# A change to a kernel

A Trainium2 kernel in raw Bass. Each change is traced through the code before it is run; then its result is given, and at the end why.

## The inputs

From the reference program:

~~~python
D_MODEL = 1024
BATCH = 1
SEQ = 512
DEPTH = 2
CTX_LEN = 256
GRID_W = 64
EPS = 1e-6
A_HEADS = 4
A_QK_DIM = 64
A_V_DIM = 2 * A_QK_DIM
A_WIDTH = A_HEADS * A_V_DIM
ROPE_FREQS = A_QK_DIM // 4
ROPE_BASE = 10000.0
Q_BLOCK = 128
B_WIDTH = D_MODEL - A_WIDTH
B_GROUPS = 4
B_GROUP_CH = B_WIDTH // B_GROUPS
B_CHUNK = 128
EV_IN = 3 * A_WIDTH + 2 * B_WIDTH
EV_SPLITS = [A_WIDTH, 2 * A_WIDTH, 3 * A_WIDTH, 3 * A_WIDTH + B_WIDTH]
CONV_WIDTH = 31
N_KEYS = 128
N_EXPERTS = N_KEYS * N_KEYS
PEER_HEADS = 8
PEER_KEY_DIM = 128
PEER_TOPK = 16
PEER_TOKEN_BLOCK = 128
N_EVEN = (DEPTH + 1) // 2
N_ODD = DEPTH // 2
kernel_name = "hybrid_diffattn_gmlp_conformer_peer_dit"
_drawn_inputs = setup_inputs
def setup_inputs(seed: int = 0) -> dict:
    key = jax.random.key(seed)
    ks = iter(jax.random.split(key, 32))
    def nrm(shape, scale):
        return jax.random.normal(next(ks), shape, jnp.float32) * scale
    D = D_MODEL
    return {
        'x': nrm((BATCH, SEQ, D), 1.0),
        'c': nrm((BATCH, D), 1.0),
        'ctx': nrm((BATCH, CTX_LEN, D), 1.0),
        'c_ctx': nrm((D,), 1.0),
        'ada_w': nrm((DEPTH, D, 6 * D), D ** -0.5),
        'ada_b': nrm((DEPTH, 6 * D), 0.02),
        'ev_w_in': nrm((N_EVEN, D, EV_IN), D ** -0.5),
        'ev_w_out': nrm((N_EVEN, A_WIDTH + B_WIDTH, D), (A_WIDTH + B_WIDTH) ** -0.5),
        'ev_q_gain': 1.0 + nrm((N_EVEN, A_QK_DIM), 0.05),
        'ev_k_gain': 1.0 + nrm((N_EVEN, A_QK_DIM), 0.05),
        'ev_lam': nrm((N_EVEN, 4, A_QK_DIM), 0.1),
        'ev_subln_g': 1.0 + nrm((N_EVEN, A_V_DIM), 0.05),
        'ev_vnorm_g': 1.0 + nrm((N_EVEN, B_WIDTH), 0.05),
        'ev_vnorm_b': nrm((N_EVEN, B_WIDTH), 0.02),
        'ev_sgu_w': nrm((N_EVEN, B_GROUPS, B_CHUNK, B_CHUNK), B_CHUNK ** -0.5),
        'ev_sgu_b': 1.0 + nrm((N_EVEN, B_GROUPS, B_CHUNK), 0.05),
        'od_pw1_w': nrm((N_ODD, D, 2 * D), D ** -0.5),
        'od_pw1_b': nrm((N_ODD, 2 * D), 0.02),
        'od_dw_w': nrm((N_ODD, CONV_WIDTH, D), CONV_WIDTH ** -0.5),
        'od_dw_b': nrm((N_ODD, D), 0.02),
        'od_ln_g': 1.0 + nrm((N_ODD, D), 0.05),
        'od_ln_b': nrm((N_ODD, D), 0.02),
        'od_pw2_w': nrm((N_ODD, D, D), D ** -0.5),
        'od_pw2_b': nrm((N_ODD, D), 0.02),
        'peer_wq': nrm((DEPTH, D, PEER_HEADS * 2 * PEER_KEY_DIM), D ** -0.5),
        'peer_keys': nrm((DEPTH, PEER_HEADS, 2, N_KEYS, PEER_KEY_DIM), PEER_KEY_DIM ** -0.5),
        'peer_down': nrm((DEPTH, N_EXPERTS, D), D ** -0.5),
        'peer_up': nrm((DEPTH, N_EXPERTS, D), PEER_HEADS ** -0.5),
    }
def setup_inputs(seed=0):
    import zlib
    import numpy as np
    out = dict(_drawn_inputs(seed))
    spreads = {}
    factors = {'ev_q_gain': 4.748,
     'ev_k_gain': 4.454,
     'ev_vnorm_b': 3.445,
     'od_pw1_b': 6.762,
     'od_dw_b': 4.88,
     'od_ln_g': 3.077,
     'od_ln_b': 6.589,
     'od_pw2_b': 4.6}
    for name, (base, spread) in spreads.items():
        noise = np.random.default_rng([zlib.crc32(name.encode()), seed]).standard_normal(out[name].shape)
        drawn = base * np.exp(spread * noise) if base else spread * noise
        out[name] = __import__('jax').numpy.asarray(drawn.astype(out[name].dtype))
    for name, factor in factors.items():
        out[name] = (out[name] * factor).astype(out[name].dtype)
    return out
~~~

## The kernel

This version passes the check below. Parts that the changes do not touch are left out, as marked.

~~~python
from contextlib import ExitStack
import numpy as np
import concourse.bass as bass
from concourse import mybir
F32 = mybir.dt.float32
U32 = mybir.dt.uint32
ALU = mybir.AluOpType
ACT = mybir.ActivationFunctionType
AX = mybir.AxisListType
P = 128
D = 1024
KD = D // P
SEQ = 512
CTX = 256
NB = SEQ // P
NT = (SEQ + CTX) // P
LAYERS = 2
EPS = 1e-6
COLS = 512
# ... lines 20 to 36 left out
HALF = P // 2
FREED = 4
ADA_CH = [0, 12]
Q_CH, K_CH, V_CH, U_CH, VG_CH = 24, 25, 26, 27, 28
# ... lines 41 to 46 left out
SH1, SC1, G1, SH2, SC2, G2 = range(6)
class Tile:
    def __init__(self, bank, frees_before, full_after):
        self.bank, self.frees_before, self.full_after = bank, frees_before, full_after
class Chunk:
    def __init__(self, source, buf, landed, cols):
        self.source, self.buf, self.landed, self.cols, self.last_use = source, buf, landed, cols, None
class Stage:
    def __init__(self, kind, layer=None, b=None, name=None, tiles=None, which=None, src=None, dest=None, out_t=None,
                 mods=None, parts=None, first=None, last=None, cost=(0,)):
        self.kind, self.layer, self.b, self.name, self.tiles, self.which = kind, layer, b, name, tiles, which
        self.src, self.dest, self.out_t, self.mods, self.parts = src, dest, out_t, mods, parts
        self.first, self.last = first, last
        self.cost = cost
class Plan:
# ... lines 62 to 74 stand in the diff
    def tile(self, parts=1, early=False):
        d = self.DUOS if early else self.n % self.DUOS
        self.n += not early
        t = Tile(d, self.uses[d], [self.fulls[d] + i + 1 for i in range(parts)])
        self.uses[d] += 1
        self.fulls[d] += parts
# ... lines 81 to 87 stand in the diff
        return c
    def used(self, chunk, tile, part):
        chunk.last_use = (tile.bank, tile.full_after[part])
    def take(self, name, k=1):
        before = self.counts.get(name, 0)
        self.counts[name] = before + k
        return before
# ... lines 95 to 107 stand in the diff
        s = Stage("side_ada", parts=[], cost=(1,) * (4 * len(sections) + 5))
        for layer, sec in sections:
            chunks = [self.chunk(ADA_CH[layer] + 2 * sec + j, early=True) for j in range(2)]
# ... lines 111 to 113 left out
            s.parts.append((layer, sec, chunks, self.tile(2, early=True), sec in (G1, G2) and layer == 0))
# ... lines 115 to 117 left out
    def gate_row(self, layer, sec):
        s = Stage("gate_row", layer=layer, which=sec, cost=(2,))
        s.tile = self.tile()
        s.mods = self.mod_counts[layer, sec]
# ... lines 122 to 132 stand in the diff
        s.x_updates = self.so_far("x_updated")
        s.topk_before = self.so_far("topk_ready")
        s.mod = max(self.mod_counts[mods], self.mod_counts[mods[0], mods[1] + 1])
        s.std = self.take("std_ready")
        s.h = self.take("h_ready")
        s.ht = self.take("ht_ready")
        s.tile = self.tile()
        if dest:
# ... lines 141 to 148 stand in the diff
        for n in range(len(tiles) + 1):
            if n < len(tiles):
                s.proj[n] = self.tile()
            if n:
                s.turn[n - 1] = self.tile()
            if n < len(tiles) and beside:
                beside.proj[n] = self.tile()
# ... lines 156 to 162 left out
    def keys_and_values(self, tiles):
        v = Stage("values", tiles=tiles, cost=(3.6, 3.6) * len(tiles))
        v.proj = [None] * len(tiles)
        k = self.heads("k", tiles, K_CH, v)
        v.chunk = self.chunk(V_CH)
# ... lines 168 to 175 stand in the diff
        self.used(s.u, s.ut, 0)
        self.used(s.vg, s.vt, 0)
        s.u_ready = self.take("u_ready")
        s.var = self.take("var_ready")
        s.std = self.take("std_ready")
        s.vn = self.take("vn_ready")
        return s
    def attend(self, b):
        s = Stage("attend", b=b, cost=(8,) + (8, 2) * (HEADS - 1) + (2, 2, 4))
        s.qkt, s.v = self.so_far("qkt_ready"), self.so_far("v_ready")
        s.score, s.turn, s.out = [None] * HEADS, [None] * HEADS, [None] * HEADS
        s.score[0] = [self.tile(2), self.tile(2)]
        for h in range(HEADS):
            if h + 1 < HEADS:
                s.score[h + 1] = [self.tile(2), self.tile(2)]
            s.turn[h], s.out[h] = self.tile(), self.tile()
        s.max = self.take("max_ready", 2 * HEADS)
        s.exp = self.take("exp_ready", 2 * HEADS)
        s.mix = self.take("probs_ready", HEADS)
        s.pt = self.take("probst_ready", HEADS)
        s.o = self.take("o_ready", HEADS)
        s.ss = self.take("o_summed")
        s.std = self.take("std_ready")
        s.cat = self.take("cat_ready")
        return s
    def project(self, b, which):
        s = Stage("project", b=b, which=which, cost=(3, 3.6, 3.6, 3.6, 4) if which == "even" else (5, 3.6, 3.6, 4))
        s.rows = self.so_far("row_ready")
        if which == "even":
            s.cat = self.so_far("cat_ready")
            s.turn = self.tile()
        s.chunks = [self.chunk((OUT_CH if which == "even" else PW2_CH) + j) for j in range(2)]
        s.left_before = self.so_far("left_ready")
        s.left = self.take("left_ready") if which == "even" else None
        s.tile = self.tile(2)
        for j in range(2):
            self.used(s.chunks[j], s.tile, j)
        s.x = self.take("x_updated")
        return s
    def conv_in(self, b):
        s = Stage("conv_in", b=b, cost=(3.8,) * 16)
        s.ht = self.so_far("ht_ready")
        s.chunks = [self.chunk(PW1_CH + j) for j in (2, 0, 3, 1)]
# ... lines 219 to 231 left out
        s.left = self.take("left_ready")
        return s
    def select(self, layer, b):
        s = Stage("select", layer=layer, b=b, cost=(4.2,) * 4 + (3,) + SELECT_COST * 2)
        s.ht = self.so_far("ht_ready")
        s.chunks, s.keys, s.q, s.s = [], [], [], []
        for half in range(2):
# ... lines 239 to 241 left out
            s.q.append(self.tile(2))
            for j in range(2):
                self.used(wq[j], s.q[half], j)
            s.s.append(self.tile(2))
# ... lines 246 to 265 left out
    def beside(self, layer, b, makers, begun=()):
        phases = list(begun) + phases_of(makers)
        weight = [s.cost[n] + 1.0 for s, n in phases]
        total, spent, at = sum(weight), 0.0, 0
# ... lines 270 to 281 left out
    def later(self):
        order, held, single = [], [], False
        for s, phase in self.order:
            if s.kind == "gather" and s.last - s.first > 1:
                order += [item for items in held for item in items] + [(s, phase)]
                held = []
# ... lines 288 to 303 left out
def phases_of(makers):
    stages = [make() for make in makers]
    phases = [(s, n) for s in stages for n in range(len(s.cost))]
    for late, n, after, m in (("heads", 2, "gating", 1), ("gating", 4, "attend", 0)):
        moved = [item for item in phases if (item[0].kind, item[1]) == (late, n)]
        if moved:
            phases.remove(moved[0])
            at = [(s.kind, k) for s, k in phases].index((after, m))
# ... lines 312 to 322 left out
def make_plan():
    p = Plan()
# ... lines 325 to 330 stand in the diff
        return [lambda: p.norm(("x", b), None, ("pair", 0), (1, SH1)), lambda: p.norm(("x", b + 1), None, ("pair", 1), (1, SH1)),
                lambda: p.conv_in(b)]
# ... lines 333 to 339 stand in the diff
    kv = [item for n in range(NT) for item in ((k, 2 * n), (k, 2 * n + 1), (v, 2 * n), (v, 2 * n + 1))] + [(k, 2 * NT)]
    first_block = phases_of(even(0))
# ... lines 342 to 354 left out
def trunk_kernel(nc, A, out):
    plan = make_plan()
    with ExitStack() as ctx:
        def sb(name, shape, dt=F32):
            return ctx.enter_context(nc.sbuf_tensor(name, shape, dt))
        def sem(name):
            return ctx.enter_context(nc.semaphore(name))
        x = sb("x", [P, NB, D])
        mod = sb("mod", [P, LAYERS, 6, KD])
        ctx_mod = sb("ctx_mod", [P, 2, KD])
# ... lines 365 to 368 left out
        h2 = sb("h2", [P, 2, D])
        kept = sb("kept", [P, 6144])
        weights = sb("weights", [P, Plan.BUFS, KD, COLS])
        arena = sb("arena", [P, 8192])
        ident = sb("ident", [P, P])
# ... lines 374 to 377 left out
        cond = sb("cond", [P, 2, KD])
        cond_silu = sb("cond_silu", [P, 2, KD])
# ... lines 380 to 408 left out
        ident_half = sb("ident_half", [P, HALF])
        diag = sb("diag", [P, RING, HALF])
        psum = ctx.enter_context(nc.psum_tensor("psum", [P, 4, 2 * COLS], F32))
        ffn_out = psum[:, 3, :]
        store = ring[:].rearrange("p s n -> p (s n)")
# ... lines 414 to 420 stand in the diff
        z_t = kept[:, 0:KD * ZW].rearrange("p (k t) -> p k t", k=KD)
        def at(start, n):
# ... lines 423 to 429 stand in the diff
        qk_raw, qk_sq, qk_rot = at(2560, 512), at(3072, 512), at(3584, 512)
        u_tile, vn_tile = at(4096, 512), at(4608, 512)
# ... lines 432 to 448 left out
        cn_t = at(7168, 1024).rearrange("p (k n) -> p k n", k=KD)
        params = sem("params_landed")
# ... lines 451 to 462 stand in the diff
            "z_ready", "conv_done", "cn_ready", "pq_ready", "scores_ready", "cand_ready",
            "gate_exp", "topk_ready")}
        lam_sum, lam_exp, cond_act = sem("lam_sum"), sem("lam_exp"), sem("cond_act")
        slot_landed = [sem(f"slot_landed{i}") for i in range(RING)]
        dots_ready, diag_ready = sem("dots_ready"), sem("diag_ready")
        slots_free = sem("slots_free")
        taps_done = sem("taps_done")
        stored = sem("stored")
        sums_read = sem("sums_read")
        N_PARAMS = 11
        def half(r):
            return slice(r * HALF, (r + 1) * HALF)
        orders = {"pe": plan.order, "others": plan.later()}
        def run_phases(functions, order):
            running = {}
            for s, phase in orders[order]:
                if s.kind not in functions:
                    continue
                if phase == 0:
                    running[s.kind] = functions[s.kind](s)
                next(running[s.kind], None)
        block = ctx.enter_context(nc.Block())
        @block.sync
        def _(sp):
            sp.dma_start(cond[:], A["cond"]).then_inc(cond_landed, 16)
            sp.dma_start(ident[:], A["ident"]).then_inc(first_params, 16)
            sp.dma_start(ident_half[:], A["ident_half"]).then_inc(first_params, 16)
            sp.dma_start(ada_bias[:], A["ada_bias"]).then_inc(first_params, 16)
            def load_chunk(n):
                c = plan.chunks[n]
                if n >= Plan.BUFS:
                    sp.wait_ge(full[plan.chunks[n - Plan.BUFS].last_use[0]], plan.chunks[n - Plan.BUFS].last_use[1])
# ... lines 495 to 502 stand in the diff
            sp.dma_start(rope_cos[:], A["rope_cos"]).then_inc(params, 16)
            sp.dma_start(rope_sin[:], A["rope_sin"]).then_inc(params, 16)
            sp.dma_start(gains[:], A["gains"].partition_broadcast(P)).then_inc(params, 16)
            sp.dma_start(lam_in[:], A["lam"].partition_broadcast(P)).then_inc(params, 16)
            sp.dma_start(subln[:], A["subln"].partition_broadcast(P)).then_inc(params, 16)
            sp.dma_start(vn_gain[:], A["vn_gain"].partition_broadcast(P)).then_inc(params, 16)
            sp.dma_start(sgu_t[:], A["sgu_t"]).then_inc(params, 16)
# ... lines 510 to 516 stand in the diff
                if s.kind == "finish" and s.layer == LAYERS - 1:
                    sp.wait_ge(S["x_updated"], s.x + 1)
                    sp.dma_start(out[s.b * P:(s.b + 1) * P, :], x[:, s.b, :]).then_inc(stored, 16)
                    n_out += 1
            sp.wait_ge(stored, 16 * n_out)
# ... lines 522 to 529 stand in the diff
            table = A["experts"]
            for s, _ in plan.order:
                if s.kind != "gather" or s.first:
# ... lines 533 to 544 left out
        def _(act):
            steps = [0]
            def step(ins):
                steps[0] += 1
                ins.then_inc(act_step, 1)
                act.wait_ge(act_step, steps[0])
            def tile_ap(t, n):
                return psum[:, t.bank, 0:n]
            def await_tile(t, part=-1):
                act.wait_ge(full[t.bank], t.full_after[part])
            def evacuate(dst, t, src, name):
                await_tile(t)
                step(act.activation(dst, src, ACT.Copy))
                act.sem_inc(free[t.bank], 1)
                act.sem_inc(S[name], 1)
# ... lines 560 to 575 stand in the diff
                for layer, sec, chunks, t, is_row in s.parts:
                    yield
                    yield
                    if is_row:
                        evacuate(g1_row[:] if sec == G1 else g2_row[:], t, tile_ap(t, D), "row_ready")
                    yield
# ... lines 582 to 593 stand in the diff
                    await_tile(s.tile[t])
                    shift, scale = (ctx_mod[:, SH1], ctx_mod[:, SC1]) if t < CTX // P else (mod[:, 0, SH1], mod[:, 0, SC1])
                    for k in range(KD):
                        ins = act.activation(ht_all[:, t, k, :], tile_ap(s.tile[t], D)[:, k * P:(k + 1) * P], ACT.Identity,
# ... lines 598 to 604 stand in the diff
                act.wait_ge(lam_sum, 1)
                act.activation(inv_sum[:, 0, :], sumsq[:, 0:2], ACT.Exp).then_inc(lam_exp, 1)
                act.wait_ge(lam_exp, 1)
                yield
            def gate_row(s):
# ... lines 610 to 613 left out
            def norm(s):
# ... lines 615 to 621 left out
                if s.h:
                    act.wait_ge(S["ht_ready"], s.ht)
# ... lines 624 to 627 left out
                act.wait_ge(S["mod_ready"], s.mod)
                if s.out_t[0] == "pair":
                    dst = h_pair[:, :, s.out_t[1] * P:(s.out_t[1] + 1) * P]
                else:
                    dst = h_t
                layer, sec = s.mods
# ... lines 634 to 637 left out
                act.sem_inc(free[s.tile.bank], 1)
                act.sem_inc(S["ht_ready"], 1)
# ... lines 640 to 643 left out
            def heads(s):
                def turned(n):
                    tok = s.tiles[n]
                    dst = k_t[:, :, tok * P:(tok + 1) * P] if s.name == "k" else q_t
                    evacuate(dst, s.turn[n], tile_ap(s.turn[n], 512).rearrange("p (h n) -> p h n", h=HEADS), "qkt_ready")
                for n in range(len(s.tiles)):
                    yield
                    if n:
                        act.wait_ge(S["qk_rotated"], s.turned + n)
                    evacuate(qk_raw, s.proj[n], tile_ap(s.proj[n], 512), "raw_ready")
                    signal("qk_copied", act.activation(qk_sq, qk_raw, ACT.Square))
                    act.wait_ge(S["qk_summed"], s.summed + n + 1)
                    signal("std_ready", act.activation(std[:], sumsq[:], ACT.Sqrt, bias=eps[:], scale=1.0 / QK))
                    if n:
                        turned(n - 1)
                    yield
                turned(len(s.tiles) - 1)
                yield
            def values(s):
# ... lines 663 to 666 left out
            def gating(s):
                yield
                evacuate(u_tile, s.ut, tile_ap(s.ut, 512), "u_ready")
                yield
                yield
                act.wait_ge(S["var_ready"], s.var + 1)
                signal("std_ready", act.activation(std[:, 0:1], meanvar[:, 1:2], ACT.Sqrt, bias=eps[:]))
                yield
            def attend(s):
# ... lines 676 to 697 left out
            def project(s):
                if s.which == "even":
                    evacuate(h_t.rearrange("p k n -> p (k n)"), s.turn, tile_ap(s.turn, 1024), "left_ready")
                yield
            def conv_in(s):
                for j in range(4):
                    for _ in range(3):
                        yield
                    if j % 2 == 0:
# ... lines 707 to 714 left out
                        act.sem_inc(free[t.bank], 1)
                        act.sem_inc(S["sig_ready"], 1)
                    yield
            def conv(s):
# ... lines 719 to 729 left out
                act.sem_inc(free[t.bank], 1)
                act.sem_inc(S["left_ready"], 1)
# ... lines 732 to 752 left out
            def gather(s):
                base = s.index * SLOTS_PER_BLOCK
                for n in range(s.first, s.last):
                    k = n % RING
                    act.wait_ge(dots_ready, base + n + 1)
                    step(act.activation(acts[:, k:k + 1], dots[:, k:k + 1], ACT.Gelu))
# ... lines 759 to 765 stand in the diff
            steps = [0]
            def issue(ins):
                steps[0] += 1
                ins.then_inc(dve_step, 1)
            def settle():
                dve.wait_ge(dve_step, steps[0])
            def step(ins):
                issue(ins)
                settle()
# ... lines 775 to 778 left out
            def tile_ap(t, n):
                return psum[:, t.bank, 0:n]
# ... lines 781 to 786 stand in the diff
                step(dve.reciprocal(rstd[:, 0:NT], std[:, 0:NT]))
# ... lines 788 to 793 stand in the diff
                    dve.wait_ge(full[tile.bank], tile.full_after[0])
                    shift, scale = (ctx_mod[:, SH1], ctx_mod[:, SC1]) if t < CTX // P else (mod[:, 0, SH1], mod[:, 0, SC1])
                    for k in range(KD):
                        issue(dve.tensor_scalar(ht_all[:, t, k, :], tile_ap(tile, D)[:, k * P:(k + 1) * P], scale[:, k:k + 1],
# ... lines 798 to 808 stand in the diff
                step(dve.tensor_scalar(subln[:], subln[:], 1.0 - LAM_INIT, None, ALU.mult))
                dve.wait_ge(lam_exp, 1)
                step(dve.scalar_tensor_tensor(out=neg_lam[:], in0=inv_sum[:, 0, 1:2], scalar=-LAM_INIT, in1=inv_sum[:, 0, 0:1],
# ... lines 812 to 829 stand in the diff
                        return
                    dve.wait_ge(full[t.bank], t.full_after[-1])
# ... lines 832 to 834 left out
                    dve.sem_inc(free[t.bank], 1)
                    dve.sem_inc(S["mod_ready"], 1)
                for p, (layer, sec, chunks, t, is_row) in enumerate(s.parts):
                    if p >= 2:
                        columns(*s.parts[p - 2])
                    for j in range(2):
                        c, acc_j = chunks[j], mod_acc[2 * (p % 2) + j]
                        dve.wait_ge(landed[c.buf], c.landed)
                        if p >= 2:
                            before = s.parts[p - 2][3]
                            dve.wait_ge(full[before.bank], before.full_after[j])
                        for k in range(KD):
# ... lines 847 to 849 left out
                            else:
                                ins = dve.scalar_tensor_tensor(out=acc_j, in0=weight, scalar=scale, in1=acc_j,
# ... lines 852 to 855 left out
                        dve.sem_inc(S["acc_ready"], 1)
# ... lines 857 to 862 left out
            def norm(s):
# ... lines 864 to 868 left out
            def heads(s):
# ... lines 870 to 899 left out
            def gating(s):
# ... lines 901 to 960 left out
            def project(s):
                for _ in range(len(s.cost) - 1):
                    yield
                t = s.tile
                dve.wait_ge(full[t.bank], t.full_after[-1])
                dve.wait_ge(S["row_ready"], s.rows)
                step(dve.tensor_tensor(h_tile, tile_ap(t, 1024), g1_row[:], ALU.mult))
                dve.sem_inc(free[t.bank], 1)
                signal("x_updated", dve.tensor_tensor(x[:, s.b, :], x[:, s.b, :], h_tile, ALU.add))
                yield
# ... lines 971 to 1032 left out
            def select(s):
# ... lines 1034 to 1058 left out
                def combine(half):
                    heads, slots = slice(4 * half, 4 * half + 4), slice(64 * half, 64 * half + 64)
# ... lines 1061 to 1071 left out
                for half in range(2):
# ... lines 1073 to 1075 left out
                    lists, heads = range(8 * half, 8 * half + 8), range(4 * half, 4 * half + 4)
# ... lines 1077 to 1101 left out
            def finish(s):
# ... lines 1103 to 1105 left out
                for n in range(2):
                    for r in range(2):
                        held = half(r ^ n)
# ... lines 1109 to 1111 left out
                dve.sem_inc(sums_read, 1)
# ... lines 1113 to 1117 left out
        def _(pe):
            def claim(t):
                if t.frees_before:
                    pe.wait_ge(free[t.bank], t.frees_before)
            def turn(t, src, n):
# ... lines 1123 to 1125 left out
                ins.then_inc(full[t.bank], 1)
# ... lines 1127 to 1131 left out
            def linear(t, part, left, c, begin=True):
                pe.wait_ge(landed[c.buf], c.landed)
                if part == 0 and begin:
                    claim(t)
                dst = psum[:, t.bank, part * COLS:(part + 1) * COLS]
                for k in range(KD):
                    if k == KD // 2:
                        yield
                    ins = pe.matmul(dst, left[:, k, :], buffers[c.buf][:, k, :], start=k == 0 and begin, stop=k == KD - 1,
                                    skip_group_check=not begin)
                ins.then_inc(full[t.bank], 1)
            def linear_t(t, part, right, c):
                pe.wait_ge(landed[c.buf], c.landed)
                if part == 0:
                    claim(t)
                for g in range(COLS // P):
                    if g == 2:
                        yield
                    dst = psum[:, t.bank, part * COLS + g * P:part * COLS + (g + 1) * P]
                    for k in range(KD):
# ... lines 1152 to 1176 stand in the diff
                n = s.parts[0][2][0].last_use[1]
                for p, (layer, sec, chunks, t, is_row) in enumerate(s.parts):
                    for j in range(2):
                        acc_j = mod_acc[2 * (p % 2) + j]
                        pe.wait_ge(S["acc_ready"], n)
# ... lines 1182 to 1194 left out
                        ins.then_inc(full[t.bank], 1)
                        yield
                        yield
# ... lines 1198 to 1203 stand in the diff
            def lam(s):
                pe.wait_ge(params, 16 * N_PARAMS)
                yield
            def gate_row(s):
                pe.wait_ge(S["mod_ready"], s.mods)
                claim(s.tile)
                rows(tile_of(s.tile), lambda k: mod[:, s.layer, s.which, k:k + 1], True, True).then_inc(full[s.tile.bank], 1)
# ... lines 1211 to 1213 left out
            def norm(s):
# ... lines 1215 to 1218 left out
                if s.dest:
                    pe.wait_ge(S["ht_ready"], s.ht + 1)
                    turn(s.back, h_t.rearrange("p k n -> p (k n)"), KD)
                yield
            def heads(s):
# ... lines 1224 to 1232 stand in the diff
                turned(len(s.tiles) - 1)
                yield
            def values(s):
                for n, tok in enumerate(s.tiles):
# ... lines 1237 to 1245 stand in the diff
                for g in range(GROUPS):
                    ins = pe.matmul(psum[:, s.mt.bank, g * P:(g + 1) * P], sgu_t[:, g, :], vn_tile[:, g * P:(g + 1) * P],
                                    start=True, stop=True)
                ins.then_inc(full[s.mt.bank], 1)
                yield
            def attend(s):
                pe.wait_ge(S["qkt_ready"], s.qkt)
                pe.wait_ge(S["v_ready"], s.v)
                def score(h):
                    for c in range(2):
# ... lines 1256 to 1258 left out
                        for lo, hi in ((0, COLS), (COLS, KEYS)):
                            pe.matmul(psum[:, t.bank, lo:hi], q_t[r, h, :], k_t[r, h, lo:hi], start=True, stop=True).then_inc(
# ... lines 1261 to 1263 left out
                for h in range(HEADS):
# ... lines 1265 to 1275 left out
                    ins.then_inc(full[t.bank], 1)
                    yield
            def project(s):
                if s.which == "even":
                    pe.wait_ge(S["cat_ready"], s.cat)
                    turn(s.turn, cat, KD)
                    yield
                    pe.wait_ge(S["left_ready"], s.left + 1)
                    left = h_t
                else:
                    pe.wait_ge(S["left_ready"], s.left_before)
                    left = cn_t
                    claim(s.tile)
                    rows(tile_of(s.tile), lambda k: conv_par[:, 3, k:k + 1], True, False)
                for j in range(2):
                    yield from linear(s.tile, j, left, s.chunks[j], begin=s.which == "even")
                    yield
            def conv_in(s):
                pe.wait_ge(S["ht_ready"], s.ht)
                for j in range(4):
# ... lines 1296 to 1298 left out
                    for g in range(COLS // P):
# ... lines 1300 to 1302 left out
                        if g == COLS // P - 1:
                            ins.then_inc(full[t.bank], 1)
# ... lines 1305 to 1314 left out
            def select(s):
                pe.wait_ge(S["ht_ready"], s.ht)
                for half in range(2):
# ... lines 1318 to 1321 left out
                    pe.wait_ge(landed[c.buf], c.landed)
# ... lines 1323 to 1326 left out
                    for g in range(8):
                        ins = pe.matmul(psum[:, t.bank, g * P:(g + 1) * P], pq_t[:, 8 * half + g, :], keys[:, g * P:(g + 1) * P],
                                        start=True, stop=True)
                        if g % 4 == 3:
                            ins.then_inc(full[t.bank], 1)
                    yield
            def gather(s):
                base = s.index * SLOTS_PER_BLOCK
                if s.first == 0:
                    if s.index:
                        pe.wait_ge(sums_read, s.index)
                    else:
                        pe.wait_ge(free[Plan.DUOS], plan.uses[Plan.DUOS])
# ... lines 1340 to 1342 left out
                for i in range(s.first, s.last):
                    k = i % RING
                    pe.wait_ge(diag_ready, base + i + 1)
                    for n in range(2):
                        for r in range(2):
                            rows_in, rows_out = half(r), half(r ^ n)
                            pe.matmul(ffn_out[rows_out, r * COLS:(r + 1) * COLS], diag[rows_in, k, :],
                                      ring[rows_in, k, D + n * COLS:D + (n + 1) * COLS], start=False, stop=True,
                                      skip_group_check=True).then_inc(slots_free, 1)
# ... lines 1352 to 1358 stand in the diff
    def chunked(w):
        return w.reshape(KD, P, -1, COLS).transpose(2, 1, 0, 3).reshape(-1, P, KD * COLS)
    f = np_.float32
    keys = i["peer_keys"].reshape(LAYERS, 2 * PH, N_KEYS, P).transpose(3, 0, 1, 2).reshape(1, P, 2 * 2048)
    chunks = np_.concatenate([
# ... lines 1364 to 1375 left out
    return {
        "x": i["x"][0], "ctx": i["ctx"][0],
        "cond": columns(np_.stack([i["c"][0], i["c_ctx"]])),
        "ident": np_.eye(P, dtype=f), "ident_half": np_.tile(np_.eye(P // 2, dtype=f), (2, 1)),
# ... lines 1380 to 1405 left out
~~~

## The check

Each version is built for the chip and then run in the instruction-level simulator with its race detector on. The run must end, and the outputs must be finite and agree with the reference within bounds. A version can fail by a data race, a semaphore race, a deadlock, NaN or inf, wrong values, a read of memory that it has not written, or a refusal by the build. The simulator fills memory that was never written with NaN and refuses most reads of bytes that still belong to an earlier tile.

## Change 1, to the kernel above

~~~diff
--- before.py
+++ after.py
@@ -62,13 +62,14 @@
     DUOS = 3
     BUFS = 2
     EARLY = 2
+    FIRST = 2
     def __init__(self):
         self.uses = [0] * (self.DUOS + 1)
         self.fulls = [0] * (self.DUOS + 1)
         self.n = 0
         self.chunks = []
         self.early_chunks = []
-        self.landed = [0] * (self.BUFS + self.EARLY)
+        self.landed = [0] * (self.BUFS + self.EARLY + self.FIRST)
         self.counts = {}
         self.order = []
         self.mod_counts = {}
@@ -81,7 +82,11 @@
         return t
     def chunk(self, source, cols=(0, KD * COLS), early=False):
         line = self.early_chunks if early else self.chunks
-        b = self.BUFS + len(line) % self.EARLY if early else len(line) % self.BUFS
+        if early:
+            n = len(line)
+            b = self.BUFS + (n if n < self.EARLY + self.FIRST else n % self.EARLY)
+        else:
+            b = len(line) % self.BUFS
         self.landed[b] += 16
         c = Chunk(source, b, self.landed[b], cols)
         line.append(c)
@@ -95,13 +100,15 @@
     def so_far(self, name):
         return self.counts.get(name, 0)
     def ada(self, layer, sections):
-        s = Stage("ada", layer=layer, parts=[], cost=(7, 7, 2) * len(sections))
+        s = Stage("ada", layer=layer, parts=[], cost=(2, 2, 2, 2, 1))
         for sec in sections:
-            chunks = [self.chunk(ADA_CH[layer] + 2 * sec + j, early=sec == SH1) for j in range(2)]
-            line = self.tile(2, early=True)
             for j in range(2):
-                self.used(chunks[j], line, j)
-            s.parts.append((sec, chunks, line, self.tile(early=True), self.take("mod_ready")))
+                c, t = self.chunk(ADA_CH[layer] + 2 * sec + j, early=True), self.tile(4)
+                self.used(c, t, 3)
+                s.parts.append((sec, j, c, t, self.take("line_ready")))
+        s.column = self.tile(2 * len(sections), early=True)
+        for sec in sections:
+            self.take("mod_ready")
             self.mod_counts[layer, sec] = self.so_far("mod_ready")
         return s
     def side_ada(self, sections):
@@ -122,11 +129,10 @@
         self.take("row_ready")
         return s
     def front_norms(self):
-        s = Stage("front_norms", cost=(2, 12))
+        s = Stage("front_norms", cost=(2, 4, 12))
         s.std = self.take("std_ready")
         s.h = self.take("h_ready", NT)
         s.tile = [self.tile() for _ in range(NT)]
-        self.take("ht_ready", NT)
         return s
     def norm(self, src, dest, out_t, mods):
         s = Stage("norm", src=src, dest=dest, out_t=out_t, mods=mods, cost=(2, 4, 3) if dest else (2, 4))
@@ -141,8 +147,8 @@
             s.back = self.tile()
             s.h2 = self.take("h2_ready")
         return s
-    def heads(self, name, tiles, source, beside=None):
-        s = Stage("heads", name=name, tiles=tiles, cost=(3.6, 4) * len(tiles) + (2,))
+    def heads(self, name, tiles, source, beside=None, first=False):
+        s = Stage("heads", name=name, tiles=tiles, first=first, cost=(3.6, 4) * len(tiles) + (2,))
         s.ht = self.so_far("ht_ready")
         s.chunk = self.chunk(source)
         s.proj, s.turn = [None] * len(tiles), [None] * len(tiles)
@@ -168,8 +174,8 @@
         self.used(v.chunk, v.proj[-1], 0)
         self.take("v_ready", len(tiles))
         return k, v
-    def gating(self, b):
-        s = Stage("gating", b=b, cost=(3.6, 3.6, 3.6, 4, 3))
+    def gating(self, b, first=False):
+        s = Stage("gating", b=b, first=first, cost=(3.6, 3.6, 3.6, 4, 3))
         s.ht = self.so_far("ht_ready")
         s.u, s.vg = self.chunk(U_CH), self.chunk(VG_CH)
         s.ut, s.vt, s.mt = self.tile(), self.tile(), self.tile()
@@ -325,6 +331,9 @@
     def ffn_prep(layer, b):
         return [lambda: p.norm(("x", b), ("h2", b % 2), ("one", 0), (layer, SH2)), lambda: p.select(layer, b)]
     def even(b):
+        if b == 0:
+            return [lambda: p.heads("q", [CTX // P], Q_CH, first=True), lambda: p.gating(b, first=True),
+                    lambda: p.attend(b), lambda: p.project(b, "even")] + ffn_prep(0, b)
         return [lambda: p.norm(("x", b), None, ("one", 0), (0, SH1)), lambda: p.heads("q", [b + CTX // P], Q_CH),
                 lambda: p.gating(b), lambda: p.attend(b), lambda: p.project(b, "even")] + ffn_prep(0, b)
     def pointwise(b):
@@ -333,7 +342,7 @@
     def odd(b):
         return [lambda: p.conv(b), lambda: p.project(b, "odd")] + ffn_prep(1, b)
     first, norms = p.ada(0, [SH1, SC1]), p.front_norms()
-    p.order += [(first, 0), (first, 1), (first, 2), (norms, 0), (first, 3), (first, 4), (first, 5), (norms, 1)]
+    p.order += [(first, 0), (first, 1), (norms, 0), (first, 2), (first, 3), (norms, 1), (first, 4), (norms, 2)]
     p.run(Stage("lam"))
     k, v = p.keys_and_values(list(range(NT)))
     rest = p.side_ada([(0, G1), (0, G2), (0, SH2), (0, SC2), (1, SH1), (1, SC1), (1, G1), (1, SH2), (1, SC2), (1, G2)])
@@ -414,7 +423,8 @@
         ht_all = store[:, 0:6144].rearrange("p (t k n) -> p t k n", t=NT, k=KD)
         ctx_x = store[:, 6144:8192].rearrange("p (t n) -> p t n", t=CTX // P)
         buffers = [weights[:, i] for i in range(Plan.BUFS)] + [
-            store[:, 8192 + i * KD * COLS:8192 + (i + 1) * KD * COLS].rearrange("p (k n) -> p k n", k=KD) for i in range(Plan.EARLY)]
+            store[:, 8192 + i * KD * COLS:8192 + (i + 1) * KD * COLS].rearrange("p (k n) -> p k n", k=KD) for i in range(Plan.EARLY)] + [
+            held[:, 0:KD * COLS].rearrange("p (k n) -> p k n", k=KD) for held in (store, kept)]
         k_t = kept[:, 0:3072].rearrange("p (h t) -> p h t", h=HEADS)
         v_all = kept[:, 3072:6144].rearrange("p (t n) -> p t n", t=NT)
         ZW = SEQ + 2 * PAD
@@ -423,7 +433,8 @@
             return arena[:, start:start + n]
         h_tile = at(0, 1024)
         front_h = [at(t * D, D) for t in range(NT)]
-        mod_line = h2[0:2, 1, :]
+        lines = [h2[:, 1, 0:COLS], h2[:, 1, COLS:D], at(7168, COLS), at(7168 + COLS, COLS)]
+        cond_wide = h2[:, 0, 0:KD * HALF].rearrange("p (k n) -> p k n", k=KD)
         mod_acc = [h2[:, 1, 0:COLS], h2[:, 1, COLS:D], store[:, 6144:6144 + COLS], store[:, 6144 + COLS:6144 + D]]
         h_t = at(1024, 1024).rearrange("p (k n) -> p k n", k=KD)
         q_t = at(2048, 512).rearrange("p (h n) -> p h n", h=HEADS)
@@ -451,12 +462,12 @@
         cond_landed, first_params = sem("cond_landed"), sem("first_params_landed")
         x_landed = sem("x_landed")
         consts = sem("consts_ready")
-        landed = [sem(f"chunk_landed{i}") for i in range(Plan.BUFS + Plan.EARLY)]
+        landed = [sem(f"chunk_landed{i}") for i in range(Plan.BUFS + Plan.EARLY + Plan.FIRST)]
         full = [sem(f"psum_full{i}") for i in range(Plan.DUOS + 1)]
         free = [sem(f"psum_free{i}") for i in range(Plan.DUOS + 1)]
         act_step, dve_step = sem("act_step"), sem("dve_step")
         S = {n: sem(n) for n in (
-            "raw_ready", "line_ready", "acc_ready",
+            "raw_ready", "line_ready", "acc_ready", "even_ready", "odd_ready",
             "std_ready", "h_ready", "ht_ready", "h2_ready", "row_ready", "mod_ready", "qk_copied", "qk_summed", "qk_rotated",
             "qkt_ready", "v_ready", "u_ready", "var_ready", "vn_ready", "max_ready", "exp_ready",
             "probs_ready", "probst_ready", "o_ready", "o_summed", "cat_ready", "left_ready", "x_updated", "sig_ready",
@@ -495,8 +506,6 @@
                 lo, hi = c.cols
                 sp.dma_start(buffers[c.buf].rearrange("p k n -> p (k n)")[:, 0:hi - lo],
                              A["chunks"][c.source, :, lo:hi]).then_inc(landed[c.buf], 16)
-            load_chunk(0)
-            load_chunk(1)
             sp.dma_start(ctx_x, A["ctx"].rearrange("(t p) n -> p t n", p=P)).then_inc(x_landed, 16)
             sp.dma_start(x[:], A["x"].rearrange("(t p) n -> p t n", p=P)).then_inc(x_landed, 16)
             sp.dma_start(iota16[:], A["iota16"]).then_inc(params, 16)
@@ -510,7 +519,9 @@
             sp.dma_start(sgu_bias[:], A["sgu_bias"]).then_inc(params, 16)
             sp.dma_start(taps[:], A["taps"]).then_inc(params, 16)
             sp.dma_start(conv_par[:], A["conv_par"]).then_inc(params, 16)
-            for n in range(2, len(plan.chunks)):
+            before = plan.early_chunks[2]
+            sp.wait_ge(landed[before.buf], before.landed)
+            for n in range(len(plan.chunks)):
                 load_chunk(n)
             n_out = 0
             for s, _ in plan.order:
@@ -522,8 +533,8 @@
         @block.gpsimd
         def _(pool):
             for n, c in enumerate(plan.early_chunks):
-                if n >= Plan.EARLY:
-                    used = plan.early_chunks[n - Plan.EARLY].last_use
+                if n >= Plan.EARLY + Plan.FIRST:
+                    used = plan.early_chunks[n - Plan.EARLY - Plan.FIRST * (n < 2 * Plan.EARLY + Plan.FIRST)].last_use
                     pool.wait_ge(S["acc_ready"] if used[0] == "acc_ready" else full[used[0]], used[1])
                 pool.dma_start(buffers[c.buf].rearrange("p k n -> p (k n)"), A["chunks"][c.source]).then_inc(landed[c.buf], 16)
             pool.wait_ge(S["acc_ready"], plan.so_far("acc_ready"))
@@ -560,16 +571,10 @@
             act.wait_ge(first_params, 48)
             act.wait_ge(cond_landed, 16)
             act.activation(cond_silu[:], cond[:], ACT.Silu).then_inc(cond_act, 1)
+            act.wait_ge(consts, 4)
+            act.activation(cond_wide[:, :, 0:2], cond[:].rearrange("p c k -> p k c"), ACT.Silu).then_inc(cond_act, 1)
             def signal(name, ins):
                 ins.then_inc(S[name], 1)
-            def ada(s):
-                for sec, chunks, line, column, modded in s.parts:
-                    yield
-                    if modded:
-                        act.wait_ge(S["mod_ready"], modded)
-                    evacuate(mod_line, line, psum[0:2, line.bank, :], "line_ready")
-                    yield
-                    yield
             def side_ada(s):
                 for _ in range(5):
                     yield
@@ -582,12 +587,13 @@
                     yield
             def front_norms(s):
                 act.wait_ge(x_landed, 32)
-                act.wait_ge(consts, 3)
+                act.wait_ge(consts, 4)
                 for t in range(NT):
                     src = ctx_x[:, t, :] if t < CTX // P else x[:, t - CTX // P, :]
                     ins = act.activation(front_h[t], src, ACT.Square, accum_out=sumsq[:, t:t + 1])
                 step(ins)
                 signal("std_ready", act.activation(std[:, 0:NT], sumsq[:, 0:NT], ACT.Sqrt, bias=eps[:], scale=1.0 / D))
+                yield
                 yield
                 act.wait_ge(S["mod_ready"], 2)
                 for t in range(0, NT, 2):
@@ -598,7 +604,7 @@
                                              bias=shift[:, k:k + 1], scale=scale[:, k:k + 1])
                     step(ins)
                     act.sem_inc(free[s.tile[t].bank], 1)
-                    act.sem_inc(S["ht_ready"], 1)
+                    act.sem_inc(S["even_ready"], 1)
                 yield
             def lam(s):
                 act.wait_ge(params, 16 * N_PARAMS)
@@ -759,7 +765,7 @@
                     step(act.activation(shares_of[:, k:k + 1], acts[:, k:k + 1], ACT.Copy, scale=gate[:, s.b % 2, n:n + 1]))
                     act.activation(diag[:, k, :], ident_half[:], ACT.Copy, scale=shares_of[:, k:k + 1]).then_inc(diag_ready, 1)
                 yield
-            run_phases({"ada": ada, "side_ada": side_ada, "front_norms": front_norms, "lam": lam, "norm": norm, "heads": heads, "values": values, "gate_row": gate_row, "gating": gating, "attend": attend,
+            run_phases({"side_ada": side_ada, "front_norms": front_norms, "lam": lam, "norm": norm, "heads": heads, "values": values, "gate_row": gate_row, "gating": gating, "attend": attend,
                         "project": project, "conv_in": conv_in, "conv": conv, "select": select, "gather": gather}, "others")
         @block.vector
         def _(dve):
@@ -781,6 +787,7 @@
             dve.memset(eps[:], EPS).then_inc(consts, 1)
             dve.memset(zero_row[:], 0.0).then_inc(consts, 1)
             dve.memset(ones[:], 1.0).then_inc(consts, 1)
+            dve.memset(cond_wide, 0.0).then_inc(consts, 1)
             dve.wait_ge(first_params, 48)
             def front_norms(s):
                 dve.wait_ge(S["std_ready"], s.std + 1)
@@ -788,6 +795,7 @@
                 for t in range(NT):
                     src = ctx_x[:, t, :] if t < CTX // P else x[:, t - CTX // P, :]
                     signal("h_ready", dve.tensor_scalar(front_h[t], src, rstd[:, t:t + 1], None, ALU.mult))
+                yield
                 yield
                 for t in range(1, NT, 2):
                     tile = s.tile[t]
@@ -798,11 +806,11 @@
                                                 shift[:, k:k + 1], ALU.mult, ALU.add))
                     settle()
                     dve.sem_inc(free[tile.bank], 1)
-                    dve.sem_inc(S["ht_ready"], 1)
+                    dve.sem_inc(S["odd_ready"], 1)
                 yield
             def lam(s):
                 dve.wait_ge(params, 16 * N_PARAMS)
-                dve.wait_ge(S["ht_ready"], NT)
+                dve.wait_ge(S["even_ready"], NT // 2)
                 lam_prod = qk_raw[:, 0:2 * QK].rearrange("p (a n) -> p a n", a=2)
                 step(dve.tensor_tensor(lam_prod, lam_in[:, 0:4:2, :], lam_in[:, 1:4:2, :], ALU.mult))
                 dve.tensor_reduce(sumsq[:, 0:2], lam_prod, AX.X, ALU.add).then_inc(lam_sum, 1)
@@ -812,18 +820,24 @@
                                               op0=ALU.add, op1=ALU.subtract))
                 yield
             def ada(s):
-                for sec, chunks, line, column, modded in s.parts:
-                    yield
-                    yield
-                    dve.wait_ge(full[column.bank], column.full_after[-1])
-                    both = tile_ap(column, 2 * KD).rearrange("p (k c) -> p c k", c=2)
-                    for dst, c in ((ctx_mod[:, sec, :], 1), (mod[:, s.layer, sec, :], 0)):
-                        issue(dve.scalar_tensor_tensor(out=dst, in0=both[:, c, :], scalar=1.0 if sec == SC1 else 0.0,
+                for n, (sec, j, c, t, line) in enumerate(s.parts):
+                    dve.wait_ge(full[t.bank], t.full_after[-1])
+                    step(dve.tensor_copy(lines[n], psum[:, t.bank, 0:COLS]))
+                    step(dve.tensor_tensor(lines[n], lines[n], psum[:, t.bank, COLS:D], ALU.add))
+                    dve.sem_inc(free[t.bank], 1)
+                    dve.sem_inc(S["line_ready"], 1)
+                    yield
+                column = s.column
+                dve.wait_ge(full[column.bank], column.full_after[-1])
+                for sec in (SH1, SC1):
+                    both = psum[:, column.bank, 2 * KD * sec:2 * KD * (sec + 1)].rearrange("p (k c) -> p c k", c=2)
+                    for dst, i in ((ctx_mod[:, sec, :], 1), (mod[:, s.layer, sec, :], 0)):
+                        issue(dve.scalar_tensor_tensor(out=dst, in0=both[:, i, :], scalar=1.0 if sec == SC1 else 0.0,
                                                        in1=ada_bias[:, s.layer, sec, :], op0=ALU.add, op1=ALU.add))
                     settle()
-                    dve.sem_inc(free[column.bank], 1)
                     dve.sem_inc(S["mod_ready"], 1)
-                    yield
+                dve.sem_inc(free[column.bank], 1)
+                yield
             def side_ada(s):
                 def columns(layer, sec, chunks, t, is_row):
                     if is_row:
@@ -1152,25 +1166,31 @@
                         ins = pe.matmul(dst, buffers[c.buf][:, k, g * P:(g + 1) * P], right[:, k, :], start=k == 0, stop=k == KD - 1)
                 ins.then_inc(full[t.bank], 1)
             def ada(s):
-                pe.wait_ge(cond_act, 1)
-                for sec, chunks, line, column, modded in s.parts:
-                    for j in range(2):
-                        c = chunks[j]
-                        pe.wait_ge(landed[c.buf], c.landed)
-                        if j == 0:
-                            claim(line)
-                        for k in range(KD):
-                            ins = pe.matmul(psum[0:2, line.bank, j * COLS:(j + 1) * COLS], cond_silu[:, :, k], buffers[c.buf][:, k, :],
-                                            start=k == 0, stop=k == KD - 1)
-                        ins.then_inc(full[line.bank], 1)
-                        yield
-                    pe.wait_ge(S["line_ready"], modded + 1)
-                    claim(column)
-                    for k in range(KD):
-                        ins = pe.matmul(psum[:, column.bank, 2 * k:2 * k + 2], mod_line[:, k * P:(k + 1) * P], ident[0:2, 0:2],
-                                        start=True, stop=True)
-                    ins.then_inc(full[column.bank], 1)
-                    yield
+                def column(n):
+                    pe.wait_ge(S["line_ready"], n + 1)
+                    if n == 0:
+                        claim(s.column)
+                    for g in range(COLS // P):
+                        at_col = 2 * (n * (COLS // P) + g)
+                        ins = pe.matmul(psum[:, s.column.bank, at_col:at_col + 2], lines[n][:, g * P:(g + 1) * P],
+                                        ident_half[:, 0:2], start=True, stop=True)
+                    ins.then_inc(full[s.column.bank], 1)
+                pe.wait_ge(cond_act, 2)
+                for n, (sec, j, c, t, line) in enumerate(s.parts):
+                    pe.wait_ge(landed[c.buf], c.landed)
+                    claim(t)
+                    for k in range(0, KD, 2):
+                        for i in range(2):
+                            for r in range(2):
+                                ins = pe.matmul(psum[half(i), t.bank, r * COLS:(r + 1) * COLS], cond_wide[half(r), k + i, :],
+                                                buffers[c.buf][half(r), k + i, :], start=k == 0, stop=k == KD - 2)
+                                if k == KD - 2:
+                                    ins.then_inc(full[t.bank], 1)
+                    if n:
+                        column(n - 1)
+                    yield
+                column(len(s.parts) - 1)
+                yield
             def side_ada(s):
                 for _ in range(5):
                     yield
@@ -1198,6 +1218,8 @@
             def front_norms(s):
                 yield
                 for t in range(NT):
+                    if t == 2:
+                        yield
                     pe.wait_ge(S["h_ready"], s.h + t + 1)
                     turn(s.tile[t], front_h[t], KD)
                 yield
@@ -1224,9 +1246,12 @@
                 def turned(n):
                     pe.wait_ge(S["qk_rotated"], s.turned + n + 1)
                     turn(s.turn[n], qk_rot, HEADS)
-                pe.wait_ge(S["ht_ready"], s.ht)
+                if s.ht:
+                    pe.wait_ge(S["ht_ready"], s.ht)
                 for n in range(len(s.tiles)):
-                    yield from linear(s.proj[n], 0, ht_all[:, s.tiles[n]] if s.name == "k" else h_t, s.chunk)
+                    if s.name == "k":
+                        pe.wait_ge(S["odd_ready"] if s.tiles[n] % 2 else S["even_ready"], s.tiles[n] // 2 + 1)
+                    yield from linear(s.proj[n], 0, ht_all[:, s.tiles[n]] if s.name == "k" or s.first else h_t, s.chunk)
                     if n:
                         turned(n - 1)
                     yield
@@ -1237,9 +1262,10 @@
                     yield from linear(s.proj[n], 0, ht_all[:, tok], s.chunk)
                     yield
             def gating(s):
-                yield from linear(s.ut, 0, h_t, s.u)
-                yield
-                yield from linear(s.vt, 0, h_t, s.vg)
+                left = ht_all[:, CTX // P] if s.first else h_t
+                yield from linear(s.ut, 0, left, s.u)
+                yield
+                yield from linear(s.vt, 0, left, s.vg)
                 yield
                 pe.wait_ge(S["vn_ready"], s.vn + 1)
                 claim(s.mt)
@@ -1352,7 +1378,7 @@
                 yield
             pe.sem_inc(slots_free, FREED * RING)
             pe.wait_ge(first_params, 48)
-            pe.wait_ge(consts, 3)
+            pe.wait_ge(consts, 4)
             run_phases({"ada": ada, "side_ada": side_ada, "front_norms": front_norms, "lam": lam, "norm": norm, "heads": heads, "values": values, "gate_row": gate_row, "gating": gating, "attend": attend,
                         "project": project, "conv_in": conv_in, "conv": conv, "select": select, "gather": gather}, "pe")
 def layouts(np_, i):
~~~

### Trace

1. Hunks in order.
 - Plan gains `FIRST = 2`: two more weight buffers (4 and 5) and `landed` semaphores.
 - `chunk` gives early chunks 0..3 the buffers 2..5, later ones `2 + n % 2`.
 - `ada` becomes four parts, each one chunk and one `tile(4)`, plus one early `column` tile of four parts. Its phases become 5.
 - `front_norms` gets three phases and stops taking `ht_ready`.
 - `heads` and `gating` get `first`; `even(0)` loses its norm; the opening order changes.
 - Buffers 4 and 5 alias `store[:, 0:4096]` and `kept[:, 0:4096]`. `lines` sit in `h2[:, 1]` and arena 7168..8192; `cond_wide` sits in `h2[:, 0, 0:512]`.
 - New `even_ready` and `odd_ready`. SP's chunk loads move behind a wait; Pool's reuse index changes.
 - ACT loses `ada` and writes `cond_wide`; DVE memsets it, evacuates lines and makes columns; PE uses 64x64 tiles.
 - Waits on `consts` go from 3 to 4; `lam` waits on `even_ready`.

2. Buffer numbers. Early chunks 0,1,2,3 take 2,3,4,5; chunks 4,5,6 take 2,3,2. Pool's index `n - EARLY - FIRST * (n < 6)` gives 4→0, 5→1, 6→4, 7→5, the previous owner of the same buffer each time. Chunk 0's last use is (bank 0, 4) and chunk 1's is (bank 1, 4). Buffers 4 and 5 are loaded once. The numbers agree.

3. Do buffers 4 and 5 hit live data? `store[0:4096]` is `ht_all` for tiles 0..3; `ctx_x` is 6144..8192 and buffer 2 starts at 8192. ACT writes `ht_all` after `act.wait_ge(S["mod_ready"], 2)`. DVE does so after its own `ada` phase 4, which waited on the four column increments. PE issues the last of those after its last weight matmul, and the Trainium skill's PSUM page says matmuls start and complete in program order. `kept[0:4096]` covers `k_t` and part of `v_all`, written from PSUM tiles that PE fills later still. This aliasing closes.

4. PSUM indices in the new matmuls. `psum[half(i), t.bank, r * COLS:...]` takes contraction rows `half(r)`. Row tile r always writes bank r of the duo and column tile i its own 64 partitions. The PSUM page forbids different row tiles in one bank and allows different column tiles; that is respected. `start=k == 0` opens each (i, r) group once. Its zero region is one bank by two quadrants, so the four groups do not clear each other. `stop` and the increments fall at k=6, four increments, matching `tile(4)`.

5. Value check. Group (i, r) sums chunks k of parity i over row half r. `lines[n]` adds the two banks; rows 0,1 hold even k, rows 64,65 odd k, and other rows are zero because `cond_wide` is zero outside columns 0:2. `ident_half` is two stacked 64-wide identities, so `ident_half[:, 0:2]` adds rows 0 and 64 into column 0, and 1 and 65 into column 1. For n=0, g=0 the target column is 0; n=1, g=3 gives 14; n=2, g=0 gives 16; n=3, g=3 gives 30. DVE reads 0:16 for SH1=0 and 16:32 for SC1=1, with c=1 as the context condition. The modulation is right.

6. Is everything read there written? `dve.memset(cond_wide, 0.0)` is the fourth `consts` increment; ACT waits 4 before writing columns 0:2 and PE waits both `consts` 4 and `cond_act` 2. `ident_half` is within `first_params` 48. PE writes all 128 partitions of both banks before DVE copies them. Shapes [P, 8, 2] match on ACT's two sides.

7. Tile rotation. `ada` tiles take duos 0,1,2,0 and the norm tiles 1,2,0,1,2,0. Part 3 claims duo 0 at `free` 1, given by DVE part 0. Norm tile 0 needs duo 1 at 1, tile 1 duo 2 at 1, tile 2 duo 0 at 2, tile 3 duo 1 at 2 (ACT's tile 0), tile 4 duo 2 at 2 (DVE's tile 1), tile 5 duo 0 at 3. Could PE block before giving column 3? PE's order is parts 0..3, turns 0 and 1, column 3, then turns 2..5. Turns 0 and 1 need only frees from `ada` and `h_ready`, given in DVE's `norms` phase 0. No cycle.

8. Phase counts. DVE `ada` yields 4+1, PE 4+1, matching a cost of five. `front_norms` has three yields on ACT and DVE; on PE one at the start, one at t=2, one at the end. Alignment holds.

9. SP's wait on `landed[4]` at 16 depends on Pool's third load, which has no wait. The ctx, x and parameter loads precede it. No deadlock there.

10. `lines` reuse. `mod_acc[0]` and `[1]` alias `lines[0]` and `[1]`, but DVE starts `side_ada` after waiting for all columns. `lines[2]` and `[3]` lie above `front_h`, which ends at 6144.

11. Split readiness. PE `heads` k on tile 0 waits `even_ready` 1, tile 1 `odd_ready` 1, tile 5 `odd_ready` 3. Each semaphore has a single incrementing engine, after `step` or `settle`. `values` on tile n follows k on tile n in `kv`. `lam` writes `qk_raw` at 2560, inside `front_h[2]`; `even_ready` 3 means turn 2 was evacuated, and `sumsq` was consumed before `std_ready`.

12. Removed norm of block 0. `first` reads `ht_all[:, 2]`, which is x block 0 under the same SH1 and SC1. Ring gathers would overwrite it only after selection, downstream of attention; the exact Pool wait is left out. The next norm has `s.h` = 6 and `s.ht` = 0, so its ACT wait on `ht_ready` is for 0. What that wait protected, `front_h[0]`, was read by PE long before. Lines that slice `first_block` are left out.

13. Forecast: no fault follows from the printed lines. The riskiest access is the weight load into `store[0:4096]` under `ht_all`, closed by `act.wait_ge(S["mod_ready"], 2)` and DVE's wait on the column tile. Residual doubt lies in the group checks for interleaved quadrant groups and in the hidden ordering lines. A pass is expected.

Verdict before the run: it passes the check (chance of passing: 80 in 100).

### Result

The version passed the check. It also gave the right result on a Trainium2 chip.

## Why change 1 passed

A near version failed with a data race:

~~~text
PsumBankConflict: PSUM bank conflict (core 0): DVE READ(psum) and the earlier PE WRITE(psum) both use PSUM bank 6, partitions 0-31, and nothing orders them: the earlier instruction is PE instruction #95 and engine DVE is only synchronized with PE instructions through #72.
Prior Instruction I-18915 :  PE Matmult out=[dt.float32@psum_set+3100:[[4096, 128], [1, 2]]] in=[dt.float32@ident_half_set:[[64, 128], [1, 2]], dt.float32@arena_set+7936:[[8192, 128], [1, 128]]] start_tensor_calc=True stop_tensor_calc=True tile_size=(128, 128) tile_position=(0, 0) 
[cut]
~~~

From that version to this one:

~~~diff
--- before.py
+++ after.py
@@ -829,6 +829,6 @@
                     yield
                 column = s.column
+                dve.wait_ge(full[column.bank], column.full_after[-1])
                 for sec in (SH1, SC1):
-                    dve.wait_ge(full[column.bank], column.full_after[2 * sec + 1])
                     both = psum[:, column.bank, 2 * KD * sec:2 * KD * (sec + 1)].rearrange("p (k c) -> p c k", c=2)
                     for dst, i in ((ctx_mod[:, sec, :], 1), (mod[:, s.layer, sec, :], 0)):
~~~

The place most easily broken is the reading of the modulation columns. `s.column = self.tile(2 * len(sections), early=True)` puts all four parts of the column tile in duo 3. The columns, 0 to 31, lie in that duo's first bank, PSUM bank 6. PE fills the tile in four groups, each ending in one increment of `full`. SH1 needs only columns 0:16, so two increments would cover its bytes.

The near version waited for just that, `column.full_after[2 * sec + 1]`. The message names a PE write at offset 3100, which is 3072 + 28: column 28, so n = 3 and g = 2. A DVE read of bank 6, partitions 0-31, was unordered with it. The reader is likely the SH1 one, since SC1 waits for all four increments.

The columns do not overlap. The rule is in the message, and the Trainium skill's PSUM page agrees: a TensorE write and a VectorE read of one bank and quadrant collide even at disjoint columns. DVE was synchronized only through #72, which fits the last weight matmul of part 3 and lies before column groups 2 and 3.

Here `dve.wait_ge(full[column.bank], column.full_after[-1])` stands before the section loop, so every column write is complete before either read. The chip run was also right.

The trace in hindsight. The forecast rests on the right line, but mostly for another reason. Step 3 uses DVE's wait on "the four column increments" to protect buffer reuse, step 10 to protect the lines, and step 13 repeats it for the weight load. No step asks whether DVE reads bank 6 while PE still writes it, the hazard the near version shows. Step 4 applies the bank rule only to PE against PE.

Step 5's columns recount: 0, 14, 16 and 30. Step 7's `free` counts also recount. Step 12 rested partly on left-out lines, as it said. The result settles step 13's doubt about group checks on the quadrant groups, and for this version the hidden ordering lines.

To carry over. When one PSUM tile is filled in several counted parts and another engine reads it, check that each read is ordered with every write into that bank and quadrant, not just with the writes to the columns it reads.
